# A change to a kernel

A Trainium2 kernel in raw Bass. Each change is traced through the code before it is run; then its result is given, and at the end why.

## The inputs

From the reference program:

~~~python
D_MODEL = 1024
BATCH = 1
SEQ = 256
DEPTH = 2
CHUNK = 64
N_META = 16
Q_BLOCK = 128
N_A = max(1, DEPTH // 2)
N_B = DEPTH - N_A
N_HEADS = 8
A_HEAD_DIM = D_MODEL // N_HEADS
A_KV_HEADS = 2
IDX_HEADS = 8
IDX_DIM = 64
TOPK_MAX = 256
A_Q = N_HEADS * A_HEAD_DIM
A_KV = A_KV_HEADS * A_HEAD_DIM
A_IDXQ = IDX_HEADS * IDX_DIM
A_SPLITS = [A_Q, A_Q + A_KV, A_Q + 2 * A_KV, A_Q + 2 * A_KV + A_IDXQ,
            A_Q + 2 * A_KV + A_IDXQ + IDX_DIM]
A_IN = A_Q + 2 * A_KV + A_IDXQ + IDX_DIM + IDX_HEADS
B_HEAD_DIM = D_MODEL // (2 * N_HEADS)
B_V_DIM = 2 * B_HEAD_DIM
B_Q = 2 * N_HEADS * B_HEAD_DIM
B_KV = 2 * N_HEADS * B_HEAD_DIM + N_HEADS * B_V_DIM
REL_BUCKETS = 32
REL_MAX_DIST = 128
D_FF = 2816
CONV_W = 3
EPS = 1e-6
NEG_INF = -1e30
FAR_CHUNK = 1 << 30
N_A_2 = DEPTH // 2
N_B_2 = DEPTH - N_A_2
GMLP_BLOCK = 128
GATE_DIM = 2 * D_MODEL
A_GROUPS = 8
A_GROUP_DIM = GATE_DIM // A_GROUPS
B_HEADS = 8
QK_NOPE = 128
QK_ROPE = 64
V_HEAD = 128
Q_LORA = 384
KV_LORA = 256
def setup_inputs(seed=0):
    out = dict(first_inputs(seed))
    for name, value in second_inputs(seed + 1).items():
        if name != "x":
            out[name + "_2"] = value
    return out
def setup_inputs(seed=0):
    import zlib
    import numpy as np
    out = dict(_drawn_inputs(seed))
    spreads = {}
    factors = {'qn_a': 3.452,
     'kn_a': 3.548,
     'lam_q1': 8.0,
     'conv_b': 4.437,
     'a_ln_v_g_2': 6.651,
     'a_ln_v_b_2': 8.0,
     'b_q_norm_g_2': 8.0,
     'kv_src_norm_g_2': 5.405,
     'kv_a_norm_g_2': 4.799}
    for name, (base, spread) in spreads.items():
        noise = np.random.default_rng([zlib.crc32(name.encode()), seed]).standard_normal(out[name].shape)
        drawn = base * np.exp(spread * noise) if base else spread * noise
        out[name] = __import__('jax').numpy.asarray(drawn.astype(out[name].dtype))
    for name, factor in factors.items():
        out[name] = (out[name] * factor).astype(out[name].dtype)
    return out
~~~

## The kernel

This version passes the check below. Parts that the changes do not touch are left out, as marked.

~~~python
import numpy as np
import concourse.bass as bass
from concourse import mybir
from contextlib import ExitStack
F32 = mybir.dt.float32
F32R = mybir.dt.float32r
I32 = mybir.dt.int32
ALU = mybir.AluOpType
ACT = mybir.ActivationFunctionType
AX = mybir.AxisListType
P = 128
D = 1024
DT = D // P
META = 16
T = META + 256
TOK = {"A": (META, META + P), "B": (META + P, T), "M": (0, META)}
TT = {"A": 0, "B": 1, "M": 2}
H = 8
# ... lines 19 to 31 left out
R = 4
# ... lines 33 to 38 left out
_at, VC = 0, {}
# ... lines 40 to 43 left out
    VC[_name] = _at
    _at += _n
NV = _at
C_ID, C_SWAP, C_INV, C_HS, C_SIGN = 0, 128, 256, 257, 259
NCONST = 260
# ... lines 49 to 66 left out
TILES_C = []
for _kind, _c in BLOCKS_C:
    TILES_C += [(_kind, _c, _half) for _half in range(2 if _kind in "nv" else 1)]
_n, _t = 0, 4
for _s in STAGES:
    _s.n0, _s.t0 = _n, _t
# ... lines 73 to 79 stand in the diff
        ARRIVED.append(_slot[len(ARRIVED) % R])
SPLITS = {"in": 0, "up0": 8, "kvb": 16, "qb": 24, "up1": 32, "gv": 40, "gu": 40, "mlp0": 48,
          "kva": 56, "qa": 64, "mlp1": 72}
NORM = {"in": 0, "up0": 1, "kvb": 2, "up1": 3, "gv": 4, "mlp0": 5, "kva": 6, "mlp1": 7, "out": 8}
CONV_IN, CONV_OUT = [0, META - (CONV - 1)], [0, META]
# ... lines 85 to 94 left out
for _p in range(1, 4):
    for _n, _o in enumerate((3, 5, 7, 9)):
        SUMS_B[12 * _p + _o] = [4 * _p + _n]
SQUARED_B = [j for j, (kind, _) in enumerate(TILES_B) if kind != "v"]
# ... lines 99 to 114 left out
def build(nc, x, meta, table, w_in_a, w_o_a, w_kv_b, w_q_b, w_o_b, w_up, w_down, a_w_in, a_w_s,
          a_b_s, a_w_out, b_w_q_a, b_w_q_b, b_w_o, kv_w_a, kv_w_b, mlp_w1, mlp_w2, positions,
          vecs, lams, consts, onehot, out):
    with ExitStack() as ctx:
        def sb(name, shape, dt=F32):
            return ctx.enter_context(nc.sbuf_tensor(name, shape, dt))
        def sem(name):
            return ctx.enter_context(nc.semaphore(name))
# ... lines 123 to 125 left out
        xh, xl = split_x[:, 0, :, :], split_x[:, 1, :, :]
        wide_h, wide_l = split_w[:, 0, :], split_w[:, 1, :]
        w_raw = sb("w_raw", [P, R, 1024])
        w_hi, w_lo = sb("w_hi", [P, R, 1024], F32R), sb("w_lo", [P, R, 1024], F32R)
# ... lines 130 to 133 left out
        vec = sb("vec", [P, NV])
        cst = sb("cst", [P, NCONST])
        ones = sb("ones", [P, P])
        neg_half = sb("neg_half", [P, 48])
        acc, sq_t = sb("acc", [P, T]), sb("sq_t", [P, T])
        rb = sb("rb", [P, T])
        small = sb("small", [P, 402])
        bank = [ctx.enter_context(nc.psum_tensor(f"bank{i}", [P, 512], F32)) for i in range(8)]
        stream, misc = bank[:4], bank[4:]
# ... lines 143 to 145 left out
        ident = cst[:, C_ID:C_ID + P]
        swap = cst[:, C_SWAP:C_SWAP + P]
        headcol = cst[:, C_HS:C_HS + 2]
        x_nat = skew[:, 0:3072].rearrange("p (t d) -> p t d", t=3)
# ... lines 150 to 164 left out
        def rcol(inst, tt, what=None):
# ... lines 166 to 173 left out
        S = {k: sem(k) for k in (
# ... lines 175 to 179 left out
        raw_loaded = [sem(f"raw_loaded{i}") for i in range(R)]
        steps = {"dve": 0, "pool": 0}
        def done(eng, ins, which):
            steps[which] += 1
            ins.then_inc(S[which + "_step"], 1)
            eng.wait_ge(S[which + "_step"], steps[which])
        def loads(name, i, j):
            def kt(w, k0, k1, c, n, c0=0, i_per=0):
                src = w[k0 * P:k1 * P, col(i, i_per, c, n)].rearrange("(k p) m -> p k m", p=P)
# ... lines 189 to 305 left out
        (wi_turned, idx_relu, rel_read, idx_sc, a_sq, a_ssq, v_turned, fk_ready, v_read, fk_spread,
# ... lines 307 to 310 left out
         idx_used, ob_sum, skew_masked) = [sem(k) for k in names]
        fq_ready, half_added = sem("fq_ready"), sem("half_added")
        meta_pair = sem("meta_pair")
        c_half, c_keys = sem("c_half"), sem("c_keys")
        kp_parted = sem("kp_parted")
        om_squared, om_summed, om_mean, om_fac, om_spread, om_copied, om_scaled, om_hi, om_lo = [
            sem(k) for k in ("om_squared om_summed om_mean om_fac om_spread om_copied om_scaled "
# ... lines 318 to 323 stand in the diff
        ffn = {k: sem(f"ffn_{k}") for k in ("cin", "ca", "cd", "silu", "gated", "hi", "lo")}
        mlp = {k: sem(f"mlp_{k}") for k in ("hi", "sq", "lo")}
        def fac(buf, r, tt):
            return buf[:, 3 * r + tt:3 * r + tt + 1]
        def facs(buf, r0, n, tt):
            return buf[:, 3 * r0 + tt:3 * (r0 + n - 1) + tt + 1:3]
        att_sems = [sem("att_" + k) for k in (
# ... lines 331 to 333 left out
        class Att:
            def __init__(self, name, maps, base, meta, fq):
                self.name, self.maps, self.base, self.meta, self.fq = name, maps, base, meta, fq
                self.ob = {"a": 0, "b": 8, "c": 8}[name]
                self.units = [(hh, qt) for qt in "AB" for hh in range(H)]
                if name == "b":
                    self.units = [(hh, qt) for hh in range(H) for qt in "AB"]
                if name == "c":
                    self.units = [(2 * i + e, qt) for i in range(4) for qt in "AB" for e in range(2)]
# ... lines 343 to 345 left out
            def keys(self, qt):
                lo = META if self.name == "c" else 0
                return lo, TOK[qt][1]
            def blocks(self, qt):
                own = {"A": ["A"], "B": ["A", "B"]}[qt]
                return own if self.name == "c" else own + ["M"]
        def half_heads(att, buf, r0, tt=None):
            v = buf[:, 0:24 * att.maps].rearrange("p (m x) -> p m x", m=att.maps)
# ... lines 354 to 362 left out
            eng.wait_ge(att.ol, att.ob + 8)
            if att.name == "a":
                eng.wait_ge(att.mo, att.meta + 1)
        SKEW_IN = 16 * P // SHIFTS
        INDEX = {6: [0, 1], 7: [2, 3, 4], 8: [5, 6, 7], 9: [8, 9], 10: [10, 11], 11: [12, 13],
# ... lines 368 to 374 stand in the diff
                return raw, lambda buf: buf[:, n % R, :]
# ... lines 376 to 381 stand in the diff
            return bk[:, P * (u % 2):P * (u % 2 + 1)]
        def lg_b(u):
            if u in (12, 14):
                return [stream[2][:, 144 * m:144 * (m + 1)] for m in range(2)]
            return LG_B
# ... lines 387 to 392 left out
        def bank_c(e):
            return stream[2 + e % 2]
        TURNED_C = misc[3]
        def tiles_before(e, keys):
            return sum((kind == "n") == keys for kind, _, _ in TILES_C[:e])
# ... lines 398 to 401 left out
        OUT_BANK = misc[0:3] + [stream[(ST["mlpd1"].t0 + 4) % R]]
        def out_columns(q, half):
            return vbuf[:, 1024 * q + 512 * half:1024 * q + 512 * (half + 1)]
        def unit_step(x):
            return divmod(x - UNIT0_B, 3) if x >= UNIT0_B else (-1, -1)
# ... lines 407 to 413 stand in the diff
        META_TP = {"a": stream[3], "b": SUM_B[:, 3 * P:4 * P]}
        META_OUT, META_SUM, META_FAC = SUM_B[:, 0:P], SUM_B[:, 3 * P:3 * P + 1], SUM_B[:, P:2 * P]
        bias_a = {"A": vbuf[:, 0:8 * 144].rearrange("p (h x) -> p h x", h=8),
                  "B": vbuf[:, 2944:2944 + 8 * T].rearrange("p (h x) -> p h x", h=8)}
        def sweep(eng, s, group, peel=None, straight=False):
# ... lines 419 to 424 left out
                    for g in range(4):
                        group(s, i, g)
            else:
                for g in range(s.groups):
                    group(s, None, g)
# ... lines 430 to 437 stand in the diff
                    sp.wait_ge(S["lo_ready"], at(i, per, n - R + 1))
                kind = BLOCKS_C[j][0] if s.name == "cq" else ""
                w = 512 if kind in ("n", "v") else WIDTH.get(s.name, P)
                slot = w_raw[:, n % R, :].rearrange("p (k m) -> p k m", m=w)
                for (k0, k1, c0, c1), src in loads(s.name, i, j):
                    dst = slot[:, k0:k1, c0:c1]
                    if kind in ("n", "v"):
                        dst = slot[:, k0, :].rearrange("p (h c) -> p h c", h=4)
                    if isinstance(src, list):
# ... lines 447 to 455 stand in the diff
                    sp.dma_start(lam_sb[0:64, :], lams).then_inc(S["lam_loaded"], 16)
            for s in STAGES:
                sweep(sp, s, lambda s, i, g: [load(s, i, 4 * s.bpg, g * s.bpg + b)
                                              for b in range(s.bpg)], peel=False)
            for half in range(2):
                for q in range(2):
                    sp.wait_ge(out_scaled if q else S["out_copied"], half + 1)
                    sp.dma_start(out[P * q:P * (q + 1), 512 * half:512 * (half + 1)],
                                 out_columns(q, half)).then_inc(S["out_stored"], 16)
            sp.wait_ge(S["out_stored"], 16 * 4)
        @block.tensor
        def _(pe):
            def step(s, i, g, b, body):
                j = g * s.bpg + b
                pe.wait_ge(S["lo_ready"], at(i, 4 * s.bpg, s.n0 + j + 1))
                body((s.n0 + j) % R).then_inc(S["block_done"], 1)
            def mm3(dst, lo, hi, mov_h, mov_l, first, last):
                pe.matmul(dst, lo, mov_h, start=first, stop=False)
                pe.matmul(dst, hi, mov_l, start=False, stop=False)
                return pe.matmul(dst, hi, mov_h, start=False, stop=last)
# ... lines 476 to 478 left out
            def bank_free(s, i, g, k=0):
                pe.wait_ge(S["tile_read"], at(i, 4 * s.tpg, s.t0 + g * s.tpg + k - R + 1))
            def product(s, i, g, mh, ml, t0, ready, nk, both=None, m=P):
                bank_free(s, i, g)
                dst = stream[(s.t0 + g) % R][0:m, 0:T - t0 if both is None else 512]
                for b in range(s.bpg):
                    k0 = 8 * b
                    k1 = min(k0 + 8, nk)
                    def body(slot):
                        for k in range(k0, k1):
                            if i is None:
                                ready(k)
                            w = slice((k - k0) * P, (k - k0) * P + m)
                            if both is None:
                                ins = mm3(dst, w_lo[:, slot, w], w_hi[:, slot, w], mh(k), ml(k),
                                          k == 0, k == nk - 1)
                            else:
                                ins = mm2(dst, w_lo[:, slot, w], w_hi[:, slot, w], mh(k),
                                          both(k), k == 0, k == nk - 1)
                        return ins
                    step(s, i, g, b, body)
            def from_x(s, t0=0):
                base = SPLITS[s.name]
                def ready(k):
                    pe.wait_ge(S["x_lo"], base + k + 1)
                both = (lambda k: split_x[:, :, k, t0:T]) if s.name in HALVES else None
                return dict(mh=lambda k: xh[:, k, t0:T], ml=lambda k: xl[:, k, t0:T], t0=t0,
                            ready=ready, nk=DT, both=both)
            def from_xb(s, t0=0):
                def ready(k):
                    pe.wait_ge(S["x_lo"], SPLITS[s.name] + k + 1)
# ... lines 510 to 525 left out
                tiles = "AB" if t0 else "ABM"
# ... lines 527 to 541 left out
            def head_squares(r0, slot, ssq_sem, sums=misc[2], every_row=False):
# ... lines 543 to 548 left out
            def logits(att, q_of, u):
# ... lines 550 to 559 left out
                if att.name == "a":
                    pe.wait_ge(keep_ready, TT[qt] + 1)
# ... lines 562 to 567 left out
            def turn_probs(att, v):
                hh, qt = att.units[v]
                bk = tp_bank(att, v)
                pe.wait_ge(att.p, att.base + v + 1)
                if att.name == "b":
                    bk = TP_B
# ... lines 574 to 630 left out
            def meta_turn(att):
                pe.wait_ge(att.mp, att.meta + 1)
                for hh in range(H):
                    ins = pe.transpose(META_TP[att.name][0:META, META * hh:META * (hh + 1)],
                                       lg_m[0:META, 0, hh, :], ident[0:META, 0:META])
                ins.then_inc(att.mt, 1)
            def meta_outputs(att, v_of):
# ... lines 638 to 640 left out
                for hh in range(0, H, n):
                    prob, val = pt_m[0:META, hh:hh + n, :], v_of(hh, "M")[0:META, :]
# ... lines 643 to 645 left out
            def meta_sums_b():
                pe.wait_ge(om_squared, 1)
                pe.matmul(META_SUM, meta_sq, ones[:, 0:1], start=True, stop=True)\
                    .then_inc(om_summed, 1)
            def meta_spread_b():
# ... lines 651 to 674 stand in the diff
                pe.matmul(misc[1][:, 64:66], ones[0:64, :], lam_prod[0:64, :],
                          start=True, stop=True).then_inc(S["lam_sums"], 1)
            s = ST["in"]
# ... lines 678 to 684 stand in the diff
                    rb_sums(0, 0)
                if g == 6:
                    pe.wait_ge(S["tile_read"], s.t0 + 6)
                    pe.wait_ge(S["rb_ready"], 1)
                    for q, tt in enumerate("AB"):
                        ins = pe.transpose(misc[3][:, 8 * q:8 * q + 8],
                                           wi[0:8, TOK[tt][0]:TOK[tt][1]], ident[0:8, 0:8])
                    ins.then_inc(wi_turned, 1)
                for n in INDEX.get(g, []):
                    lo, hi = TOK["AB"[n // 8]]
                    if n == 0:
                        pe.wait_ge(rel_read, 1)
                    elif n >= 8:
                        pe.wait_ge(idx_relu, n - 1)
                    elif n >= 3:
# ... lines 700 to 708 left out
                    pe.wait_ge(S["tile_read"], s.t0 + 10)
# ... lines 710 to 732 left out
                pe.wait_ge(S["tile_read"], ST["in"].t0 + 18)
# ... lines 734 to 737 left out
            def up(name, t0, first=None):
                s = ST[name]
                def two_tiles(src):
                    for g in range(2):
                        bank_free(s, None, g)
                    for k0, k1 in ((0, DT - 1), (DT - 1, DT)):
                        for g in range(2):
                            dst = stream[(s.t0 + g) % R][:, 0:512 if src["both"] else T - src["t0"]]
                            slot = (s.n0 + g) % R
                            pe.wait_ge(S["lo_ready"], s.n0 + g + 1)
# ... lines 748 to 758 left out
                            if k1 == DT:
                                ins.then_inc(S["block_done"], 1)
                    rb_sums(NORM[name], t0)
                def group(s, i, g):
                    src = from_x(s, t0 if first is None else first)
# ... lines 764 to 785 left out
                pe.wait_ge(S["tile_read"], s.t0 + j + 1)
# ... lines 787 to 808 left out
            def squares_sums(n):
# ... lines 810 to 818 left out
                c0 = 6 * c if kind == "k" else 48 + 6 * c
# ... lines 820 to 829 left out
                pe.wait_ge(S["tile_read"],
                           s.t0 + (23 if u == 12 else TILES_B.index(("q", hh // 2 + 4)) + 1))
# ... lines 832 to 837 left out
                pe.wait_ge(S["tile_read"], s.t0 + TILES_B.index(("q", p + 4)) + 1)
# ... lines 839 to 849 left out
                    pe.wait_ge(S["tile_read"], s.t0 + 24)
# ... lines 851 to 878 left out
            for j, (kind, c) in enumerate(TILES_B):
                pe.wait_ge(S["tile_read"], s.t0 + j - 1)
                pe.wait_ge(S["lo_ready"], s.n0 + j + 1)
                mh, ml = (xbh, xbl) if kind == "q" else (xh, xl)
                slot = (s.n0 + j) % R
                for k in range(DT):
                    if j == 0:
                        pe.wait_ge(S["x_lo"], SPLITS["kvb"] + k + 1)
                    if j == 3:
                        pe.wait_ge(S["x_lo"], SPLITS["qb"] + k + 1)
# ... lines 889 to 893 left out
                ins.then_inc(S["block_done"], 1)
# ... lines 895 to 902 left out
            pe.wait_ge(S["tile_read"], s.t0 + 24)
# ... lines 904 to 936 left out
            for g in range(3):
# ... lines 938 to 940 left out
                pe.wait_ge(S["lo_ready"], s.n0 + g + 1)
                heads_into(g, 0, 6)
            for g in range(3):
                heads_into(g, 6, 8).then_inc(S["block_done"], 1)
# ... lines 945 to 952 left out
            for g in range(4):
                for k in range(2):
                    bank_free(s, None, g, k)
                for b in range(4):
                    def body(slot):
                        w = w_hi[:, slot, :].rearrange("p (k m) -> p k m", k=2)
                        wl_ = w_lo[:, slot, :].rearrange("p (k m) -> p k m", k=2)
                        for kk in range(2):
                            k = 2 * b + kk
                            if g == 0:
                                pe.wait_ge(S["x_lo"], SPLITS["gv"] + k + 1)
# ... lines 964 to 998 left out
            pe.wait_ge(S["tile_read"], s.t0)
# ... lines 1000 to 1037 left out
                    pe.wait_ge(S["tile_read"], s.t0 - 1 + e)
# ... lines 1039 to 1041 left out
                    pe.wait_ge(S["tile_read"], s.t0 + tiles_before(e - 1, False))
            def block_c(b, halves=(0, 1)):
                kind, c = BLOCKS_C[b]
                slot = (s.n0 + b) % R
                pe.wait_ge(S["lo_ready"], s.n0 + b + 1)
                for half in halves if kind in "nv" else (0,):
                    e = TILES_C.index((kind, c, half))
                    free_c(e)
                    bk = bank_c(e)
# ... lines 1051 to 1070 left out
                    else:
                        ins.then_inc(S["block_done"], 1)
            def swap_c(c):
                pe.wait_ge(S["tile_read"], s.t0 + tiles_before(TILES_C.index(("r", c, 0)) + 1, False))
# ... lines 1075 to 1081 left out
                pe.wait_ge(S["tile_read"],
                           s.t0 + tiles_before(TILES_C.index(("q", hh // 2, 0)) + 1, False))
# ... lines 1084 to 1089 left out
                    pe.wait_ge(S["tile_read"], s.t0 + 2)
                if v == 8:
                    pe.wait_ge(S["tile_read"],
                               s.t0 + tiles_before(TILES_C.index(("v", 1, 1)) + 1, False))
# ... lines 1094 to 1110 left out
            def heads_into(g, k0, k1):
                slot = (wo.n0 + g) % R
# ... lines 1113 to 1117 left out
            def first_heads(g, k0, k1):
                pe.wait_ge(S["tile_read"], wo.t0)
                pe.wait_ge(att_c.ol, att_c.ob + (7 if g == 2 else 6 if k1 == 6 else 4))
                pe.wait_ge(S["lo_ready"], wo.n0 + g + 1)
# ... lines 1122 to 1150 left out
            for g in range(3):
                heads_into(g, 6, 8).then_inc(S["block_done"], 1)
# ... lines 1153 to 1188 left out
        def _(act):
            def prep(s, i, j):
# ... lines 1191 to 1193 left out
                act.wait_ge(raw_loaded[n % R], at(i, 32 * per // R, ARRIVED[n]))
                if i is not None or n >= R:
                    act.wait_ge(S["block_done"], at(i, per, n - R + 1))
                act.activation(w_hi[:, n % R, :], w_raw[:, n % R, :], ACT.Copy)\
                   .then_inc(S["hi_ready"], 1)
# ... lines 1199 to 1205 left out
                act.wait_ge(S["tile_read"], at(i, 4 * s.tpg, s.t0 + g * s.tpg + k + 1))
            def residual(s, i, g):
                name, off = GAIN[s.name]
                read(s, i, g)
                act.activation(seg(xh_flat, i, 4, g, T, 0, T), seg(h_flat, i, 4, g, T, 0, T),
                               ACT.Copy, scale=vcol(name, i, 4, off + g)).then_inc(S["x_hi"], 1)
# ... lines 1212 to 1214 left out
                    act.wait_ge(S["tile_read"], s.t0)
# ... lines 1216 to 1227 left out
            def turned(att, v):
# ... lines 1229 to 1232 left out
                act.activation(pt[:, v % 2, 0:nb, :], tp_bank(att, v)[:, 0:P * nb],
                               ACT.Copy).then_inc(att.pt, 1)
# ... lines 1235 to 1240 left out
            def meta_turned(att):
                act.wait_ge(att.mt, att.meta + 1)
                act.activation(pt_m[0:META, :, :],
                               META_TP[att.name][0:META, 0:P].rearrange("p (h t) -> p h t", h=8),
                               ACT.Copy).then_inc(att.mpt, 1)
            def attention(att, beside=None):
                n = len(att.units)
                own_meta = att.name != "c"
                for u in range(-2, n + 1):
# ... lines 1250 to 1259 left out
                    if u == 12 and own_meta:
                        act.wait_ge(att.mpv, att.meta + 1)
                        act.activation(aoh[:, :, 0:META],
                                       META_LG["a"][0][:, 0:P].rearrange("p (h t) -> p h t", h=8),
                                       ACT.Copy).then_inc(att.mo0, 1)
                    if u >= 2 and u % 2 == 0:
# ... lines 1266 to 1269 left out
                        act.activation(aoh[:, hh:hh + 2, lo:hi],
                                       PV_BANK[w % 2][:, 0:2 * P]
                                       .rearrange("p (h t) -> p h t", h=2),
                                       ACT.Copy).then_inc(att.oh, 1)
# ... lines 1274 to 1293 left out
            def value_b(h):
# ... lines 1295 to 1299 left out
                act.activation(vn_b[0:META, 2, P * h:P * (h + 1)], MB_B[0:META, 2 * P:3 * P],
                               ACT.Copy).then_inc(mb_read, 1)
# ... lines 1302 to 1305 left out
            def squares_b(n):
# ... lines 1307 to 1311 left out
                    act.wait_ge(S["tile_read"], ST["kvb"].t0 + j + 1)
                    act.activation(sq_b[n % 2], qk[:, 8 + c, :], ACT.Square).then_inc(b_sq, 1)
                    return
                act.wait_ge(S["block_done"], ST["kvb"].n0 + j + 1)
# ... lines 1316 to 1323 left out
                act.activation(sq_b[n % 2], stream[2 + j % 2][:, 0:T], ACT.Square).then_inc(b_sq, 1)
                act.wait_ge(b_sq, n + 1)
                act.sem_inc(S["tile_read"], 1)
# ... lines 1327 to 1342 left out
            def last_units_b():
# ... lines 1344 to 1366 left out
                act.activation(meta_fac, META_FAC, ACT.Copy).then_inc(om_copied, 1)
                act.wait_ge(om_scaled, 1)
                act.activation(aoh[:, :, 0:META], meta_out.rearrange("p (h t) -> p h t", h=8),
                               ACT.Copy).then_inc(om_hi, 1)
                square_b(15)
                high_b(6)
# ... lines 1373 to 1404 stand in the diff
                    tt = "ABM"[g - 1]
                    n = TOK[tt][1] - TOK[tt][0]
                    if g > 1:
                        act.wait_ge(x_squared, g - 1)
                    act.activation(scr[0:n, 1088:2112], x_nat[0:n, TT[tt], :], ACT.Square,
                                   accum_out=ms_all[0:n, TT[tt]:TT[tt] + 1]).then_inc(x_squared, 1)
                if g >= 6:
                    if g == 6:
                        act.wait_ge(S["tile_read"], s.t0 + 6)
                        act.wait_ge(x_squared, 3)
                    act.wait_ge(S["block_done"], s.n0 + g + 1)
                    bk = stream[(s.t0 + g) % R][:, 0:T]
                    if g not in (8, 9):
# ... lines 1418 to 1422 left out
                        act.activation(u_ring[:, k % 4, :], bk, ACT.Square).then_inc(a_sq, 1)
                    dst = (qk[:, 8 + g - 6, :] if g < 8 else vr_a[:, g - 8, :] if g < 10
                           else qk[:, g - 10, :])
                    act.activation(dst, bk, ACT.Copy).then_inc(S["tile_read"], 1)
                for n in INDEX.get(g, []):
                    hi = TOK["AB"[n // 8]][1]
# ... lines 1429 to 1447 left out
            def up(layer):
                c0 = CONV_OUT[layer]
# ... lines 1450 to 1485 left out
            def gv_after(s, i, g):
                act.wait_ge(S["block_done"], s.n0 + 4 * (g + 1))
# ... lines 1488 to 1491 left out
                                   scale=rcol(4, q)).then_inc(S["tile_read"], 1)
            stage("gv", gv_after)
            def high_product(c):
                act.wait_ge(gp_prod, c + 1)
                act.activation(wide_h[:, 256 * c:256 * (c + 1)], c_ring[:, c % 4, META:T],
                               ACT.Copy).then_inc(gp_hi, 1)
# ... lines 1498 to 1539 left out
            def evict_c(kind, c, half=0):
                bk = bank_c(TILES_C.index((kind, c, half)))
                if kind == "v" and half == 0:
                    act.wait_ge(c_half, 2 * c + 2)
                else:
                    act.wait_ge(S["block_done"], s.n0 + BLOCKS_C.index((kind, c)) + 1)
# ... lines 1546 to 1552 left out
                ins.then_inc(S["tile_read"], 1)
# ... lines 1554 to 1556 left out
            act.wait_ge(S["tile_read"], s.t0)
# ... lines 1558 to 1604 left out
        def _(pool):
# ... lines 1606 to 1616 left out
                    pool.wait_ge(S["tile_read"], base + m + 1)
# ... lines 1618 to 1628 left out
            def up(layer):
                c0 = CONV_OUT[layer]
                def gate(s, i, g):
# ... lines 1632 to 1642 left out
                    pool.tensor_copy(high, gated).then_inc(ffn["hi"], 1)
                    pool.wait_ge(ffn["hi"], at(i, 2, pair + 1))
                    pool.tensor_tensor(seg(wide_l, i, 2, p, T, c0, T), gated, high.bitcast(F32),
                                       ALU.subtract).then_inc(ffn["lo"], 1)
                sweep(pool, ST[f"up{layer}"], gate)
            def hidden(layer):
                def square(s, i, g):
                    n = F2T * layer + g
                    pool.wait_ge(S["tile_read"], at(i, 4, s.t0 + g + 1))
# ... lines 1652 to 1656 left out
                    pool.tensor_tensor(seg(wide_l, i, 4, g, 256, 0, 256), c_ring[:, g, META:T], hi,
                                       ALU.subtract).then_inc(mlp["lo"], 1)
                sweep(pool, ST[f"mlp{layer}"], square)
            def query_factors(first, tiles):
                def part(buf):
# ... lines 1662 to 1670 left out
            def masked_bias(qt, half):
# ... lines 1672 to 1675 left out
                pool.wait_ge(roots_ready, 1 if half == 0 else 2 if qt == "A" else 3)
                pool.wait_ge(S["skew_loaded"], SKEW_IN)
                pool.wait_ge(skew_masked, 1)
                pool.tensor_tensor(dst, sk[:, 4 * half:4 * half + 4, o:o + hi],
                                   g.to_broadcast([P, 4, hi]), ALU.mult).then_inc(bias_ready, 1)
# ... lines 1681 to 1764 left out
        def _(dve):
            halves_before = [0]
            def prep(s, i, j):
# ... lines 1768 to 1770 left out
                dve.wait_ge(S["hi_ready"], at(i, per, n + 1))
                dve.tensor_tensor(w_lo[:, n % R, :], w_raw[:, n % R, :],
                                  w_hi[:, n % R, :].bitcast(F32), ALU.subtract)\
                   .then_inc(S["lo_ready"], 1)
# ... lines 1775 to 1786 left out
            def made(s, i, g):
                dve.wait_ge(S["block_done"], at(i, 4 * s.bpg, s.n0 + (g + 1) * s.bpg))
# ... lines 1789 to 1811 left out
            def residual_stage(name, t0, straight=False, beside={}):
# ... lines 1813 to 1820 left out
                       .then_inc(S["tile_read"], 1)
                def low(s, i, g):
# ... lines 1823 to 1828 left out
                    dve.scalar_tensor_tensor(seg(xl_flat, i, 4, g, T, 0, T),
# ... lines 1830 to 1832 left out
                                             ALU.mult, ALU.subtract).then_inc(S["x_lo"], 1)
# ... lines 1834 to 1857 left out
            def second(s, g):
                name, off, by, base = SECOND[s.name]
                for c in by.get(g, []):
                    dve.wait_ge(S["x_hi"], base + c + 1)
                    dve.scalar_tensor_tensor(xbl[:, c, :], h[:, c, :],
                                             vcol(name, None, 0, off + c),
                                             xbh[:, c, :].bitcast(F32),
                                             ALU.mult, ALU.subtract).then_inc(S["x_lo"], 1)
# ... lines 1866 to 1922 left out
            meta_shape = [META, H, META]
            def meta_scores(att):
# ... lines 1925 to 1937 left out
                src = lg0[0:META, :].rearrange("p (h t) -> p h t", h=n)
                dve.tensor_tensor(both, src, f, ALU.mult).then_inc(att.mread, 1)
# ... lines 1940 to 1945 left out
                dve.tensor_tensor(both, both, top.unsqueeze(2).to_broadcast(both_shape),
                                  ALU.subtract).then_inc(att.ml, 1)
            def meta_probs(att):
# ... lines 1949 to 1951 left out
                both = sq_t[0:META, 0:n * META].rearrange("p (h t) -> p h t", h=n)
# ... lines 1953 to 1959 left out
                ins = dve.tensor_tensor(both, both, sums.unsqueeze(2).to_broadcast(both_shape), ALU.mult)
# ... lines 1961 to 1965 left out
            dve.memset(ones[:, :], 1.0)
            dve.memset(vn_a[:, 2, :], 0.0)
            dve.memset(ms_all[:, 0:3], 1.0)
            dve.memset(osq, 0.0)
            dve.memset(fq_a, 1.0)
# ... lines 1971 to 1989 stand in the diff
                dve.tensor_scalar(rel_sb[0:8, :], misc[0][0:8, 0:RELS], -1.0, None, ALU.mult)\
                   .then_inc(rel_read, 1)
                dve.wait_ge(S["lam_exp"], 1)
                done(dve, dve.tensor_tensor(lam_neg, lam_e[:, 1:2], lam_e[:, 0:1], ALU.subtract),
                     "dve")
# ... lines 1995 to 2002 left out
            def topk():
                for q in range(2):
                    hi = TOK["AB"[q]][1]
# ... lines 2006 to 2010 left out
                    for _ in range(TOPK // 8):
# ... lines 2012 to 2026 left out
            def query_sums(att, half):
                for tt in "ABM":
                    n = TOK[tt][1] - TOK[tt][0]
                    f = half_heads(att, fq_a, 4 * half, TT[tt])[0:n]
                    ins = dve.tensor_scalar(f, half_heads(att, misc[2 + half], 4 * half, TT[tt])[0:n],
                                            e_scaled[0:n, TT[tt]:TT[tt] + 1], None, ALU.add)
                    if half == 1 or tt == "M":
# ... lines 2034 to 2039 left out
            def first_mean_squares():
                dve.wait_ge(x_squared, 3)
                ms = ms_all[:, 0:3]
                dve.tensor_scalar(ms, ms, 1.0 / D, EPS, ALU.mult, ALU.add)\
                   .then_inc(S["mean_sq"], 1)
                own("mean_sq", 1)
                done(dve, dve.tensor_scalar(em_all[:, 0:3], ms, EPS, None, ALU.mult), "dve")
            def in_after(s, i, g):
                if g == 4:
                    first_mean_squares()
# ... lines 2050 to 2056 stand in the diff
                if g < 6:
                    made(s, i, g)
                    bk = out_of(s, g)
                    if g == 0:
                        dst, src = ki, bk[:, 0:T]
                    elif g < 5:
                        dst, src = qi[:, g - 1, :], bk[:, 0:T]
                    else:
                        dst, src = wi[0:8, :], bk[0:8, 0:T]
                    dve.tensor_copy(dst, src).then_inc(S["tile_read"], 1)
                if g == 1:
                    tables()
                if g == 3:
                    dve.tensor_copy(ident_r, ident)
# ... lines 2071 to 2077 left out
                for n in INDEX.get(g, []):
                    q = n // 8
                    hi = TOK["AB"[q]][1]
# ... lines 2081 to 2137 left out
            def score_a(hh, qt, banks, dst, negated_top, lo, hi):
                dve.wait_ge(bias_ready, {("A", 0): 1, ("B", 0): 2, ("A", 1): 3, ("B", 1): 4}[qt, hh // 4])
# ... lines 2140 to 2145 left out
            def up(layer):
                u0, c0 = CONV_IN[layer], CONV_OUT[layer]
# ... lines 2148 to 2154 left out
                       .then_inc(S["tile_read"], 1)
# ... lines 2156 to 2184 left out
            def tile_b(j):
                kind, c = TILES_B[j]
                dve.wait_ge(S["block_done"], s_b.n0 + j + 1)
                bk = stream[2 + j % 2][:, 0:T]
                if j >= 1 and TILES_B[j - 1][0] == "q" and kind != "q":
                    dve.wait_ge(S["tile_read"], s_b.t0 + j)
# ... lines 2191 to 2205 left out
                ins.then_inc(S["tile_read"], 1)
# ... lines 2207 to 2222 left out
            def output_low(h):
                dve.wait_ge(ob_hi, h + 1)
                dve.scalar_tensor_tensor(aol[:, h, META:T], MB_B[:, 0:2 * P], gsub,
                                         aoh[:, h, META:T].bitcast(F32),
                                         ALU.mult, ALU.subtract).then_inc(mb_read, 1)
# ... lines 2228 to 2254 left out
            def last_units_b():
# ... lines 2256 to 2276 left out
                dve.tensor_tensor(aol[:, :, 0:META], meta_out.rearrange("p (h t) -> p h t", h=8),
                                  aoh[:, :, 0:META].bitcast(F32), ALU.subtract).then_inc(om_lo, 1)
# ... lines 2279 to 2304 left out
                dve.wait_ge(S["tile_read"], s.t0 + 2 * (g + 1))
# ... lines 2306 to 2349 left out
                                  ALU.mult).then_inc(S["tile_read"], 1)
# ... lines 2351 to 2356 left out
            def angles():
                turn = 2 * np.pi
                c1 = 6.28125
# ... lines 2360 to 2388 left out
                       .then_inc(S["tile_read"], 1)
# ... lines 2390 to 2398 left out
            def kva_after(s, i, g):
# ... lines 2400 to 2405 left out
                bk = out_of(s, g)[:, 0:256]
                if g < 2:
                    dve.tensor_copy(c_raw[:, g, :], bk).then_inc(S["tile_read"], 1)
# ... lines 2409 to 2411 left out
                    dve.sem_inc(S["tile_read"], 1)
# ... lines 2413 to 2427 left out
                   .then_inc(S["tile_read"], 1)
# ... lines 2429 to 2447 left out
            def keys_c(c, half):
# ... lines 2449 to 2451 left out
                else:
                    dve.wait_ge(S["block_done"], s_c.n0 + BLOCKS_C.index(("n", c)) + 1)
                bk = bank_c(TILES_C.index(("n", c, half)))
# ... lines 2455 to 2513 left out
            dve.wait_ge(S["tile_read"], ST["mlpd1"].t0 + 8)
# ... lines 2515 to 2548 left out
def kernel(**inputs):
# ... lines 2550 to 2562 left out
    vecs = np.concatenate([_columns(v) for v in parts.values()], axis=1)
    lams = np.stack([a[k].reshape(-1) for k in ("lam_q1", "lam_q2", "lam_k1", "lam_k2")], axis=1)
    consts, onehot = _constants()
    arrays = {k: (a[k][0] if k in _DROP else a[k]) for k in _INS}
    arrays.update(vecs=vecs, lams=lams, consts=consts, onehot=onehot)
# ... lines 2568 to 2581 left out
~~~

## The check

Each version is built for the chip and then run in the instruction-level simulator with its race detector on. The run must end, and the outputs must be finite and agree with the reference within bounds. A version can fail by a data race, a semaphore race, a deadlock, NaN or inf, wrong values, a read of memory that it has not written, or a refusal by the build. The simulator fills memory that was never written with NaN and refuses most reads of bytes that still belong to an earlier tile. The race detector takes semaphore waits and drains, with what follows from them, as order. Queue order serves between TensorE's matmuls and transposes, except in the row-tile case below; on another engine it does not order a compute instruction's write after an earlier compute instruction's read, whatever the distance. It also counts as data races, when nothing orders them, two engines on one PSUM bank and 32-partition quadrant, reads included; two matmuls from different row tiles of one tiling mode into one bank and quadrant; and two Pool instructions in which different Q7 cores both read or both write the same 16 partitions, the cores being counted from each operand's start partition. A wait on an engine's compute instruction covers its earlier compute instructions. Most reads of SBUF or PSUM bytes last written under another tensor's name are refused, padding included.

## Change 1, to the kernel above

~~~diff
--- before.py
+++ after.py
@@ -73,7 +73,7 @@
     _n += _s.blocks
     _t += _s.tiles
 NBLOCKS = _n
-_slot, ARRIVED = [0] * R, []
+_slot, ARRIVED = [-16] + [0] * (R - 1), []
 for _s in STAGES:
     for _j in range(_s.blocks):
         _slot[len(ARRIVED) % R] += 96 if _s.name == "cq" and BLOCKS_C[_j][0] == "r" else 32
@@ -318,6 +318,9 @@
                              "om_hi om_lo").split()]
         x_kept, x_squared = sem("x_kept"), sem("x_squared")
         last_squared, out_scaled = sem("last_squared"), sem("out_scaled")
+        x_meta_turned, first_high, first_low = sem("x_meta_turned"), sem("first_high"), sem("first_low")
+        half_loaded = sem("half_loaded")
+        x_loaded_late = {tt: sem(f"x_loaded_late_{tt}") for tt in "AB"}
         x_loaded = {tt: sem(f"x_loaded_{tt}") for tt in "ABM"}
         late_params = sem("late_params")
         keep_ready, bias_ready, fq_negated, roots_ready = [sem(k) for k in "keep_ready bias_ready fq_negated roots_ready".split()]
@@ -368,7 +371,7 @@
                  12: [14, 15]}
         def INDEX_BANK(n):
             return misc[n % 3] if n < 8 else misc[n % 2]
-        FIRST_BLOCKS = {1: [0], 6: [1], 7: [2]}
+        FIRST_HALF = {0: 0, 3: 1}
         def first_raw(n):
             raw = w_raw[:, n % R, :]
             if n > 0:
@@ -376,6 +379,10 @@
             raw = raw.rearrange("p (k m) -> p k m", k=8)[:, :, 0:64].unsqueeze(2)
             return (raw.to_broadcast([P, 8, 2, 64]),
                     lambda buf: buf[:, 0, :].rearrange("p (k e m) -> p k e m", k=8, e=2))
+        def first_half(part):
+            raw, slot = first_raw(0)
+            k = slice(4 * part, 4 * part + 4)
+            return raw[:, k], lambda buf: slot(buf)[:, k]
         LG_B, TP_B, MB_B, SUM_B = stream[0:2], misc[2], misc[0], misc[3]
         def pv_b(u):
             bk = stream[3] if u in (12, 13) else misc[1]
@@ -407,7 +414,13 @@
         def pair_columns(buf, p, c0=0):
             return buf[:, c0:c0 + 48].rearrange("p (m x) -> p m x", m=2)[:, :, 6 * p:6 * p + 6]
         LG_BANK = [[misc[0], misc[1]], [stream[2], stream[3]]]
-        X_BANK = stream + misc
+        X_PAIR = stream[1:4] + misc[0:1]
+        def x_turned_bank(c):
+            return X_PAIR[c // 2][:, 256 * (c % 2):256 * (c % 2 + 1)]
+        def x_turned_pair(p):
+            return X_PAIR[p][:, :].rearrange("p (n t) -> p n t", n=2)
+        x_turned_meta = misc[1][:, 0:DT * META].rearrange("p (n t) -> p n t", n=DT)
+        x_meta = sq_t[:, 0:DT * META].rearrange("p (n t) -> p n t", n=DT)
         TP_BANK = [misc[2], misc[3]]
         PV_BANK = [stream[0], stream[1]]
         META_LG = {"a": [misc[1]], "b": [SUM_B[:, P:2 * P], SUM_B[:, 2 * P:3 * P]]}
@@ -430,8 +443,11 @@
         block = ctx.enter_context(nc.Block())
         @block.sync
         def _(sp):
-            sp.dma_start(x_nat[:, 0, :], x[0:P, :]).then_inc(x_loaded["A"], 16)
-            sp.dma_start(x_nat[:, 1, :], x[P:2 * P, :]).then_inc(x_loaded["B"], 16)
+            def load_tokens(c0, c1, loaded):
+                for q, tt in enumerate("AB"):
+                    sp.dma_start(x_nat[:, q, c0:c1], x[P * q:P * (q + 1), c0:c1])\
+                      .then_inc(loaded[tt], 16)
+            load_tokens(0, D // 2, x_loaded)
             def load(s, i, per, j):
                 n = s.n0 + j
                 if i is not None or n >= R:
@@ -447,9 +463,14 @@
                         for k, one in enumerate(src):
                             sp.dma_start(slot[:, k0 + k, :].rearrange("p (h c) -> p h c", h=2), one)\
                               .then_inc(raw_loaded[n % R], 16)
+                    elif n == 0 and k0 == 0:
+                        sp.dma_start(dst, src).then_inc(half_loaded, 16)
                     else:
                         sp.dma_start(dst, src).then_inc(raw_loaded[n % R], 16)
+                if s.name == "in" and j == 0:
+                    load_tokens(D // 2, D, x_loaded_late)
                 if s.name == "in" and j == 2:
+                    sp.dma_start(cst[:, P:NCONST], consts[:, P:NCONST]).then_inc(late_params, 16)
                     sp.dma_start(vec[:, 16:NV], vecs[:, 16:NV]).then_inc(late_params, 16)
                     sp.dma_start(onehot_sb[0:32, :], onehot).then_inc(S["table_loaded"], 16)
                     sp.dma_start(table_sb[0:32, :], table).then_inc(S["table_loaded"], 16)
@@ -651,24 +672,50 @@
                 pe.wait_ge(om_fac, 1)
                 pe.matmul(META_FAC, meta_col[:, 1:2].to_broadcast([P, P]), ident,
                           start=True, stop=True).then_inc(om_spread, 1)
+            def warm_up(n):
+                for _ in range(n):
+                    pe.matmul(stream[0][:, 0:P], ones[:, :], ones[:, :], start=True, stop=True)
+            def turn_x(tt, c):
+                q = TT[tt]
+                ins = pe.transpose(x_turned_bank(c)[:, P * q:P * (q + 1)],
+                                   x_nat[:, q, c * P:(c + 1) * P], ident)
+                if tt == "B":
+                    ins.then_inc(S["x_turned"], 1)
+            pe.wait_ge(S["setup_dve"], 1)
+            warm_up(7)
             pe.wait_ge(S["consts_loaded"], 16)
             for bk in TP_BANK:
                 pe.transpose(bk[:, 2 * P:3 * P], ident, ident)
-            pe.wait_ge(S["setup_dve"], 1)
-            for c0 in range(0, DT, 4):
-                for tt in "MAB":
-                    lo, hi = TOK[tt]
-                    if c0 == 0:
-                        pe.wait_ge(x_loaded[tt], 16)
-                    for c in range(c0, c0 + 4):
-                        ins = pe.transpose(X_BANK[c][:, lo:hi],
-                                           x_nat[0:hi - lo, TT[tt], c * P:(c + 1) * P],
-                                           ident[0:hi - lo, 0:hi - lo])
-                        if tt == "B":
-                            ins.then_inc(S["x_turned"], 1)
+            pe.wait_ge(x_loaded["A"], 16)
+            for c in range(4):
+                turn_x("A", c)
+            pe.wait_ge(x_loaded["M"], 16)
+            for c in range(DT):
+                ins = pe.transpose(x_turned_meta[:, c, :], x_nat[0:META, 2, c * P:(c + 1) * P],
+                                   ident[0:META, 0:META])
+            ins.then_inc(x_meta_turned, 1)
+            pe.wait_ge(x_loaded["B"], 16)
+            for c in range(4):
+                turn_x("B", c)
+            warm_up(2)
+            pe.wait_ge(x_loaded_late["A"], 16)
+            for c in range(4, DT):
+                turn_x("A", c)
+            def first_product():
+                for k in range(DT):
+                    pe.wait_ge(*((first_low, 1) if k < 4 else (S["lo_ready"], 1)))
+                    pe.wait_ge(S["x_lo"], k + 1)
+                    w = slice(k * P, (k + 1) * P)
+                    ins = mm3(stream[0][:, 0:T], w_lo[:, 0, w], w_hi[:, 0, w], xh[:, k, :],
+                              xl[:, k, :], k == 0, k == DT - 1)
+                    if k in (0, 1):
+                        pe.wait_ge(x_loaded_late["B"], 16)
+                        turn_x("B", 4 + 2 * k)
+                        turn_x("B", 5 + 2 * k)
+                ins.then_inc(S["block_done"], 1)
             def tables():
                 pe.wait_ge(S["table_loaded"], 32)
-                pe.wait_ge(x_kept, 4)
+                pe.wait_ge(x_kept, 1)
                 pe.matmul(misc[0][0:8, 0:RELS], table_sb[0:32, :], onehot_sb[0:32, :],
                           start=True, stop=True).then_inc(S["rel_sums"], 1)
                 pe.wait_ge(S["lam_prod"], 1)
@@ -678,7 +725,10 @@
             qk_a = lambda hh, m: [(qk[:, hh, :], qk[:, 8 + hh // 4, :])]
             v_a = lambda hh, bl: vn_a[:, TT[bl], P * (hh // 4):P * (hh // 4 + 1)]
             for g in range(18):
-                product(s, None, g, m=8 if g == 5 else P, **from_x(s))
+                if g == 0:
+                    first_product()
+                else:
+                    product(s, None, g, m=8 if g == 5 else P, **from_x(s))
                 if g == 1:
                     tables()
                 if g == 5:
@@ -1373,32 +1423,38 @@
                 prep(ST["kvb"], None, 24)
                 scaled_b(7)
                 high_b(7)
-            act.dma_start(cst[:, :], consts).then_inc(S["consts_loaded"], 16)
+            act.dma_start(cst[:, 0:P], consts[:, 0:P]).then_inc(S["consts_loaded"], 16)
+            act.dma_start(vec[:, 0:16], vecs[:, 0:16]).then_inc(S["params_loaded"], 16)
             act.dma_start(x_nat[0:META, 2, :], meta).then_inc(x_loaded["M"], 16)
-            act.dma_start(vec[:, 0:16], vecs[:, 0:16]).then_inc(S["params_loaded"], 16)
             act.wait_ge(S["setup_dve"], 1)
             act.activation(nm[:, 0:1], ones[:, 0:1], ACT.Copy)
             act.wait_ge(S["params_loaded"], 16)
+            def first_block(n):
+                raw, slot = first_raw(n)
+                act.wait_ge(raw_loaded[n % R], ARRIVED[n])
+                act.activation(slot(w_hi), raw, ACT.Copy).then_inc(S["hi_ready"], 1)
             for c in range(DT):
                 act.wait_ge(S["x_turned"], c + 1)
-                act.activation(xh[:, c, :], X_BANK[c][:, 0:T], ACT.Copy,
+                act.activation(xh[:, c, META:T], x_turned_bank(c), ACT.Copy,
                                scale=vcol("ln_attn_g", None, 0, c)).then_inc(S["x_hi"], 1)
-                for n in FIRST_BLOCKS.get(c, []):
-                    raw, slot = first_raw(n)
-                    act.wait_ge(raw_loaded[n % R], ARRIVED[n])
-                    act.activation(slot(w_hi), raw, ACT.Copy).then_inc(S["hi_ready"], 1)
-                    if n == 1:
-                        act.wait_ge(S["tile_read"], 1)
-                        for kept in (1, 2, 3):
-                            act.wait_ge(S["x_lo"], kept + 1)
-                            act.activation(h[:, kept, :], X_BANK[kept][:, 0:T], ACT.Copy)\
-                               .then_inc(S["tile_read"], 1)
-            for c in range(4, DT):
-                act.wait_ge(S["x_lo"], c + 1)
-                act.activation(h[:, c, :], X_BANK[c][:, 0:T], ACT.Copy).then_inc(x_kept, 1)
+                if c in FIRST_HALF:
+                    part = FIRST_HALF[c]
+                    raw, slot = first_half(part)
+                    act.wait_ge(raw_loaded[0] if part else half_loaded, 16)
+                    act.activation(slot(w_hi), raw, ACT.Copy)\
+                       .then_inc(S["hi_ready"] if part else first_high, 1)
+            first_block(1)
+            act.wait_ge(S["x_lo"], 1)
+            act.activation(h[:, :, 0:META], x_turned_meta, ACT.Copy).then_inc(S["tile_read"], 1)
+            for p in range(4):
+                act.wait_ge(S["x_lo"], 2 * p + 2)
+                act.activation(h[:, 2 * p:2 * p + 2, META:T], x_turned_pair(p), ACT.Copy)\
+                   .then_inc(S["tile_read"] if p < 3 else x_kept, 1)
+                if p == 1:
+                    first_block(2)
             def in_after(s, i, g):
                 if g == 1:
-                    act.wait_ge(late_params, 16)
+                    act.wait_ge(late_params, 32)
                     act.wait_ge(S["lam_sums"], 1)
                     act.activation(lam_e, misc[1][:, 64:66], ACT.Exp).then_inc(S["lam_exp"], 1)
                 if 1 <= g <= 3:
@@ -1971,19 +2027,31 @@
             dve.memset(neg_half[:, :], -0.5).then_inc(S["setup_dve"], 1)
             own("setup_dve", 1)
             dve.wait_ge(S["params_loaded"], 16)
+            meta_shape = [P, DT, META]
+            dve.wait_ge(x_meta_turned, 1)
+            gains = vec[:, VC["ln_attn_g"]:VC["ln_attn_g"] + DT].unsqueeze(2).to_broadcast(meta_shape)
+            done(dve, dve.tensor_tensor(x_meta, x_turned_meta, gains, ALU.mult), "dve")
+            done(dve, dve.tensor_copy(xh[:, :, 0:META], x_meta), "dve")
+            dve.tensor_tensor(xl[:, :, 0:META], x_meta, xh[:, :, 0:META].bitcast(F32), ALU.subtract)
+            def first_block(n):
+                raw, slot = first_raw(n)
+                dve.wait_ge(S["hi_ready"], n + 1)
+                dve.tensor_tensor(slot(w_lo), raw, slot(w_hi).bitcast(F32), ALU.subtract)\
+                   .then_inc(S["lo_ready"], 1)
             for c in range(DT):
                 dve.wait_ge(S["x_hi"], c + 1)
-                dve.scalar_tensor_tensor(xl[:, c, :], X_BANK[c][:, 0:T],
+                dve.scalar_tensor_tensor(xl[:, c, META:T], x_turned_bank(c),
                                          vcol("ln_attn_g", None, 0, c),
-                                         xh[:, c, :].bitcast(F32), ALU.mult, ALU.subtract)\
+                                         xh[:, c, META:T].bitcast(F32), ALU.mult, ALU.subtract)\
                    .then_inc(S["x_lo"], 1)
-                if c == 0:
-                    dve.tensor_copy(h[:, 0, :], X_BANK[0][:, 0:T]).then_inc(S["tile_read"], 1)
-                for n in FIRST_BLOCKS.get(c, []):
-                    raw, slot = first_raw(n)
-                    dve.wait_ge(S["hi_ready"], n + 1)
+                if c in FIRST_HALF:
+                    part = FIRST_HALF[c]
+                    raw, slot = first_half(part)
+                    dve.wait_ge(S["hi_ready"] if part else first_high, 1)
                     dve.tensor_tensor(slot(w_lo), raw, slot(w_hi).bitcast(F32), ALU.subtract)\
-                       .then_inc(S["lo_ready"], 1)
+                       .then_inc(S["lo_ready"] if part else first_low, 1)
+            first_block(1)
+            first_block(2)
             lam_init = 0.8 - 0.6 * float(np.exp(-0.3))
             def tables():
                 dve.wait_ge(S["rel_sums"], 1)
@@ -2050,7 +2118,7 @@
                 if g == 6:
                     norm_row(0, 0)
                 if g == 0:
-                    dve.wait_ge(late_params, 16)
+                    dve.wait_ge(late_params, 32)
                     dve.wait_ge(S["lam_loaded"], 16)
                     dve.tensor_tensor(lam_prod[0:64, :], lam_sb[0:64, 0:2], lam_sb[0:64, 2:4],
                                       ALU.mult).then_inc(S["lam_prod"], 1)
~~~

### Trace

1. The diff, hunk by hunk.
- `_slot` starts at -16 for slot 0, so `ARRIVED[0]` and later slot-0 totals drop by 16.
- New semaphores: `x_meta_turned`, `first_high`, `first_low`, `half_loaded`, `x_loaded_late`.
- `FIRST_BLOCKS` becomes `FIRST_HALF = {0: 0, 3: 1}`, with `first_half(part)` as a view of block 0.
- `X_BANK` (one bank per c) becomes `X_PAIR = stream[1:4] + misc[0:1]`, two c per bank. Meta columns go to `misc[1]`, with `x_meta` in `sq_t`.
- sp: x arrives in column halves, the first piece of block 0 counts on `half_loaded`, and the rest of `cst` counts on `late_params`.
- PE: warm-up matmuls on `stream[0]`, transposes through `turn_x`, and `first_product` with four late B turns inside it; `tables` waits `x_kept` 1.
- ACT: the xh loop reads the paired banks, then h is copied by pair.
- DVE: meta columns of xh/xl, the xl loop on paired banks, halves of block 0, blocks 1 and 2; `late_params` becomes 32.

2. Loading counts. Block 0 added 32 to slot 0 before, so two DMAs of 16. One now goes to `half_loaded`, if `loads` yields one piece with `k0 == 0`; its body is left out. The remaining 16 equals `ARRIVED[0] = -16 + 32`. ACT waits `raw_loaded[0] if part else half_loaded, 16`. Slot 0 next reaches 48 at n=4, matching the DMAs issued. `late_params` gets two DMAs, 32, and both printed waits say 32. These close.

3. Warm-up. `ones` is set by a DVE memset ahead of the `neg_half` memset that increments `setup_dve`, and PE waits that at 1. A wait on an engine's compute instruction covers its earlier compute instructions. `stream[0]` is written by TensorE alone until `first_product`, whose k=0 matmul starts with `k == 0`. Closed.

4. Meta columns. `x_meta_turned` follows the eighth transpose into `misc[1]`, columns 0 to 127. DVE multiplies from there into `sq_t`, then writes xh and xl under `done` waits for the first two. The third write is covered for PE by the first `x_lo` increment, since it is earlier on DVE. ACT's later read of `misc[1]` waits `x_lo` 1, after the DVE read. One engine at a time in that bank. Closed.

5. Name scope. DVE first has `meta_shape = [META, H, META]`, and the change rebinds the same name to `[P, DT, META]` before `meta_scores` is called. Would a closure see 128 partitions? The printed uses in those helpers are `both_shape`; lines 1925-1937 and 1949-1965 are partly left out. No printed line uses the old value, so this stays a risk without a finding.

6. Banks in the first trips. `x_turned_bank(c)` gives `X_PAIR[c // 2]`: c=0 is `stream[1]` columns 0 to 255, c=1 is `stream[1]` columns 256 to 511, c=2 and 3 are `stream[2]`, 4 and 5 `stream[3]`, 6 and 7 `misc[0]`. All 128 partitions are used, hence all four quadrants.
Question: may PE still be writing a bank that ACT reads? PE issues `for c in range(4): turn_x("B", c)`. B for c=0 increments `x_turned` to 1. The next instruction, B for c=1, writes `stream[1]` columns 384 to 511, with no wait between. ACT at c=0 has `act.wait_ge(S["x_turned"], c + 1)`, so value 1 releases its read of `stream[1]` columns 0 to 255. Nothing makes ACT wait for 2, and nothing makes PE wait for ACT. The Trainium skill's PSUM page says collisions go by bank and 32-partition quadrant even at disjoint columns. The check counts this as a data race.

7. Does another wait order the pair? Before c=0, ACT waits `setup_dve` and `params_loaded`; neither follows the c=1 transpose. `half_loaded` comes after the c=0 read. PE's waits before B turns are `x_loaded["B"]` and earlier loads, none from ACT. So the pair is unordered.
The same shape holds for c=2 with B of c=3 on `stream[2]`. In `first_product`, k=0 issues B for c=4 and then c=5, both on `stream[3]`; ACT c=4 waits only 5. At k=1, c=6 and 7 repeat it on `misc[0]`.

8. ACT against DVE. DVE at c=0 waits `x_hi` 1 and reads `stream[1]` for xl. ACT, after its half-block copy, goes to c=1 with only `x_turned` 2 and reads the same bank. DVE's `x_lo` 1 is not waited on by ACT inside this loop; `act.wait_ge(S["x_lo"], 1)` stands after the loop. Reads against reads count, so this is a second unordered pair. In the version before, each c had its own bank, so neither pair existed.

9. The later h copies. ACT waits `x_lo` at 2p+2, which follows both DVE reads of bank p, so those reads are ordered. `tables` writes `misc[0]` after `x_kept` 1, the p=3 copy, and this closes.

10. `tile_read`. The initial four are now meta, p=0, 1, 2, all on ACT. PE g=1 needs 2, g=2 needs 3, g=3 needs 4. DVE's increment for g=0 follows `first_block(2)`, which waits `hi_ready` 3, which ACT gives after p=1. Thus values 1 to 3 are ACT's. The p=2 increment and DVE's g=0 increment may be unordered, so g=3's wait at 4 could be met by either. The order of prep and group in the sweep is left out, so this remains only possible.

11. Weighing. The bank sharing of steps 6 to 8 is in printed lines, is met at the first B transposes, and needs no hidden line. The `tile_read` doubt of step 10 comes later and is conditional; the `meta_shape` doubt of step 5 would strike at the build but has no printed use. The forecast is a data race by PSUM bank conflict: PE's c=1 transpose against ACT's c=0 read of `stream[1]`, with ACT's c=1 read against DVE's c=0 read next.

Verdict before the run: it fails with a data race (chance of passing: 8 in 100).

### Result

The version failed with a data race.

~~~text
PsumBankConflict: PSUM bank conflict (core 0): Activation READ(bank1) and the earlier PE WRITE(bank1) both use PSUM bank 1, partitions 0-31, and nothing orders them: the earlier instruction is PE instruction #23 and engine Activation is only synchronized with PE instructions through #22.
Prior Instruction I-1685 :  PE Matmult out=[dt.float32@bank1_set+384:[[512, 128], [1, 128]]] in=[dt.float32@cst_set:[[260, 128], [1, 128]], dt.float32@skew_set+1152:[[3200, 128], [1, 128]]] start_tensor_calc=True stop_tensor_calc=True is_transpose=True tile_size=(128, 128) tile_position=(0, 0)  update:S[x_turned]++1
Current Instruction I-9922 : ACT Activation wait:S[x_turned]>=1 out=[dt.float32r@split_x_set+16:[[4352, 128], [1, 256]]] in=[dt.float32@bank1_set:[[512, 128], [1, 256]], 0, dt.float32@vec_set:[[482, 128], [1, 1]], 0] func=ActivationFunctionType.Copy  update:S[x_hi]++1
~~~

## Trying a fix

Step 6 found this: PE #23 is B of c=1, writing bank1+384, and ACT's c=0 read waits only S[x_turned]>=1, covering #22. Step 8 adds ACT against DVE. Waits at c + 2 - c % 2 give each engine a whole pair; PE needs no change.

~~~diff
--- before.py
+++ after.py
@@ -1435,5 +1435,5 @@
                 act.activation(slot(w_hi), raw, ACT.Copy).then_inc(S["hi_ready"], 1)
             for c in range(DT):
-                act.wait_ge(S["x_turned"], c + 1)
+                act.wait_ge(S["x_turned"], c + 2 - c % 2)
                 act.activation(xh[:, c, META:T], x_turned_bank(c), ACT.Copy,
                                scale=vcol("ln_attn_g", None, 0, c)).then_inc(S["x_hi"], 1)
@@ -2040,5 +2040,5 @@
                    .then_inc(S["lo_ready"], 1)
             for c in range(DT):
-                dve.wait_ge(S["x_hi"], c + 1)
+                dve.wait_ge(S["x_hi"], c + 2 - c % 2)
                 dve.scalar_tensor_tensor(xl[:, c, META:T], x_turned_bank(c),
                                          vcol("ln_attn_g", None, 0, c),
~~~

PE finishes both B turns before ACT reads the bank, and ACT reads both halves before DVE does. No cycle arises: x_turned 6 and 8 need only x_lo 1 and 2, which need x_hi 2. The h copies already wait for both DVE reads. The main risk is the tile_read doubt of step 10, which rests on the hidden sweep order; other faults in left-out lines may also show. Chance of passing: 77 in 100.

The patched version read memory that it had not written, or went out of bounds.

~~~text
RuntimeError: Attempt to read data for psum tensor bank6 (id: 7) accessed memory that's partially uninitialized
~~~

### A second try, on top of the first

The bank conflict is gone, and a fault that it hid now shows. The first cause was right. bank6 is misc[2], since misc = bank[4:]. Before the change X_BANK had eight banks, and the M, A and B transposes wrote columns 0 to 271 of each. X_PAIR = stream[1:4] + misc[0:1] leaves misc[2] and misc[3] only the identity transpose at columns 256 to 383, and misc[1] only x_turned_meta at 0 to 127. The message names no reader. Likely a whole-partition read covers meta columns written on 16 rows, as act.activation(pt[:, v % 2, 0:nb, :] of tp_bank may. A repair can give these banks defined values on all partitions before use. The existing identity transposes can do so ahead of every reader, so widening them beats editing hidden readers.

~~~diff
--- before.py
+++ after.py
@@ -685,6 +685,7 @@
             warm_up(7)
             pe.wait_ge(S["consts_loaded"], 16)
-            for bk in TP_BANK:
-                pe.transpose(bk[:, 2 * P:3 * P], ident, ident)
+            for bk in misc[1:4]:
+                for n in range(3):
+                    pe.transpose(bk[:, P * n:P * (n + 1)], ident, ident)
             pe.wait_ge(x_loaded["A"], 16)
             for c in range(4):
~~~

Columns 0 to 383 of misc[1], misc[2] and misc[3] now hold finite values on all partitions, which covers all that the old transposes wrote there. TensorE alone touches these banks at that point, and the DVE read of misc[1] waits x_meta_turned, a later PE increment. No count changes. What remains is the tile_read doubt of step 10 and anything else that this stop hid in left-out lines. Chance of passing: 84 in 100.

The patched version passed the check.

The passing run confirms the two patches together, not on a chip; the waits cure the conflict and the transposes fill what was unwritten. Given up: DVE no longer starts on the first c of a pair before ACT has read the second. ACT could instead wait for `x_lo` at odd c. The reader was guessed from left-out lines, and no run shows that `misc[1]` or `misc[3]` needed filling. The fill gives the reader finite values; whether what it read there reaches an output cannot be told from the printed lines. The first forecast's "need only x_lo 1 and 2" is false: `pe.wait_ge(*((first_low, 1)` and `x_loaded_late` stand before those turns too.

## Why change 1 failed

Different columns do not separate two engines in PSUM: by the Trainium skill's PSUM page, conflicts go by bank and 32-partition quadrant. Before the change `X_BANK[c]` gave each c its own bank, so a semaphore counted per c was enough. With two c to a bank, each engine's access to one half has to be ordered against the other engines' accesses to both halves; waiting for the pair is one way.

The second fault has its own rule: the check refuses most reads of memory that the kernel has not written. The old x transposes also served, unmarked, as the initial fill of columns 0 to 271 of every bank, and moving them out of bank6 took that fill from a later reader.

On a chip, wherever the accesses overlap, the PSUM page gives `PSUM_COLLISION` with wrong data in the reader; the failing version was not run there.

The trace in hindsight. The forecast was right. Step 6 decided it, naming the exact pair in the message; step 7 showed that no other wait orders it. Its "none from ACT" is not exact: ACT issues the DMAs behind `consts_loaded` and `x_loaded["M"]`, and PE also waits `setup_dve`; all of these come before ACT's c=0 read, so none orders the pair. Step 8's second fault follows from the printed code but is not in the message, which reports the first fault alone; the patched version orders that pair as well.

The trace missed the unwritten columns. Step 1 noted the move away from `X_BANK`, but no step asked what the banks left behind still held, and the fault showed only once the conflict was gone.

Step 2's count of pieces and the doubts of steps 5 and 10 rested on left-out lines. The patched version keeps the load counts, the rebound `meta_shape` and the `tile_read` increments on the same instructions, so none of these fails the check there.

To carry over. When tiles that had a PSUM bank each are packed two to a bank, check every reader released by the first tile's semaphore against the second tile's write and against the other engine's reads; disjoint columns of one bank and quadrant still conflict. Then check whether later readers of the banks given up relied on the old writes to initialise them.
